# A change to a kernel

A Trainium2 kernel in raw Bass. Each change is traced through the code before it is run; then its result is given, and at the end why.

## The inputs

From the reference program:

~~~python
D_MODEL = 1024
BATCH = 1
SEQ = 256
DEPTH = 2
N_A_LAYERS = DEPTH // 2
N_B_LAYERS = DEPTH - N_A_LAYERS
DN_ALPHA = (2 * DEPTH) ** 0.25
DN_BETA = (8 * DEPTH) ** -0.25
LN_EPS = 1e-5
SSM_EXPAND = 2
SSM_D_INNER = SSM_EXPAND * D_MODEL
SSM_HEAD_DIM = 64
SSM_HEADS = SSM_D_INNER // SSM_HEAD_DIM
SSM_GROUPS = 4
SSM_STATE = 128
SSM_CONV = 4
SSM_CHUNK = 128
SSM_CONV_DIM = SSM_D_INNER + 2 * SSM_GROUPS * SSM_STATE
SSM_IN_DIM = SSM_D_INNER + SSM_CONV_DIM + SSM_HEADS
ATTN_HEAD_DIM = 64
ATTN_GROUPS = ((128, 1, 6), (512, 4, 5), (2048, 16, 5))
ATTN_HEADS = sum(g[2] for g in ATTN_GROUPS)
ATTN_WIDTH = ATTN_HEADS * ATTN_HEAD_DIM
ATTN_BLOCK = 128
N_BUCKETS = 32
MAX_DISTANCE = 2048
MOE_GROUPS = 4
MOE_EXPERTS_PER_GROUP = 8
MOE_TOP_K = 2
MOE_D_FF = 512
kernel_name = 'yoco_ssd_dilated_attn_hmoe'
~~~

The reference program's inputs, by name, type and shape:

~~~text
x: float32 [1, 256, 1024]
ssm_in_w: float32 [1, 1024, 5152]
ssm_conv_w: float32 [1, 4, 3072]
ssm_conv_b: float32 [1, 3072]
ssm_dt_bias: float32 [1, 32]
ssm_a_log: float32 [1, 32]
ssm_d: float32 [1, 32]
ssm_norm_w: float32 [1, 2048]
ssm_out_w: float32 [1, 2048, 1024]
kv_w: float32 [1024, 2048]
attn_q_w: float32 [1, 1024, 1024]
attn_o_w: float32 [1, 1024, 1024]
rel_bias: float32 [32, 16]
moe_group_w: float32 [2, 1024, 4]
moe_group_b: float32 [2, 4]
moe_expert_w: float32 [2, 4, 1024, 8]
moe_expert_b: float32 [2, 4, 8]
moe_gate_w: float32 [2, 4, 8, 1024, 512]
moe_up_w: float32 [2, 4, 8, 1024, 512]
moe_down_w: float32 [2, 4, 8, 512, 1024]
ln_g: float32 [2, 2, 1024]
ln_b: float32 [2, 2, 1024]
~~~

## The kernel

This version passes the check below. Parts that the changes do not touch are left out, as marked.

~~~python
import numpy as np
import concourse.bass as bass
from concourse import mybir
from contextlib import ExitStack
F32 = mybir.dt.float32
F32R = mybir.dt.float32r
ALU = mybir.AluOpType
ACT = mybir.ActivationFunctionType
AX = mybir.AxisListType
P = 128
D = 1024
S = 256
TB = S // P
KD = D // P
# ... lines 15 to 17 left out
G = 4
HG = NH // G
AH = 16
AGROUPS = ((0, 6), (6, 5), (11, 5))
E = 32
CAP = 64
NBLK = S // CAP
CAND = E * NBLK
NITEM = 44
assert CAND == P and NITEM >= E + (2 * S - E) // CAP + 5
# ... lines 28 to 33 stand in the diff
SCALE = HD ** -0.5
J_IN = 0
J_Z = J_IN + 6
J_OUT = J_Z + 8
# ... lines 38 to 43 stand in the diff
RC = 40
C_DTW = C_RW + 2 * KD * RC
C_LNG = C_DTW + KD * NH
C_LNB = C_LNG + 4 * KD
C_EXP = C_LNB + 4 * KD
C_THR = C_EXP + 1
C_K = C_THR + 1
C_END = C_K + 1
R_DTB, R_AL, R_DS, R_RB = 0, 32, 64, 96
R_END = R_RB + 2 * RC
def program(nc, x, xT, consts, rows, in_w, out_w, kv_w, q_w, o_w, bias_pack, gate_w, up_w, down_w,
            ln_g, ln_b, out):
    ctx = ExitStack()
    with ctx:
# ... lines 58 to 63 stand in the diff
        with nc.sbuf_tensor("split_arena", [P, arena_words], F32R) as split_arena:
            pass
        arena = ctx.enter_context(nc.sbuf_tensor("arena", [P, arena_words], F32))
        decay_rows = nc.dram_tensor("decay_rows", (NH, S), F32).ap()
        toeplitz_rows = nc.dram_tensor("toeplitz_rows", (AH, P // 4, 384), F32).ap()
        bank = [ctx.enter_context(nc.psum_tensor(f"bank{i}", [P, 512], F32)) for i in range(8)]
        top = [0]
        def take(n):
            v = arena[:, top[0]:top[0] + n]
            top[0] += n
            assert top[0] <= arena_words
            return v
        cst = take(C_END)
        row = take(R_END)
        h_at = top[0]
        h = take(TB * D).rearrange("p (t d) -> p t d", t=TB)
        hT_at = top[0]
        hT = take(KD * S).rearrange("p (k s) -> p k s", k=KD)
        lnw_at = top[0]
# ... lines 83 to 90 left out
        first_at = take(2)
        threshold = take(2)
        prior = take(64)
        folded = take(2 * RC)
        work = top[0]
# ... lines 96 to 98 left out
        y = take(TB * DI).rearrange("p (g t c) -> p g t c", g=G, t=TB)
        zs = take(2 * TB * 512).rearrange("p (b t c) -> p b t c", b=2, t=TB)
        bcT = take(8 * S).rearrange("p (k s) -> p k s", k=8)
        cbm_flat = take(TB * G * P)
        cbm = cbm_flat.rearrange("p (g c i) -> p c g i", c=TB, g=G)
        dec_flat = take(2 * HG * P)
        btok = take(G * P).rearrange("p (g n) -> p g n", g=G)
# ... lines 106 to 108 left out
        conv_at = top[0]
        conv_acc = take(2 * S).rearrange("p (b s) -> p b s", b=2)
        xcm = take(2 * S).rearrange("p (b s) -> p b s", b=2)
        xdt = arena[:, conv_at:conv_at + 4 * S].rearrange("p (c x) -> p c x", c=TB)
        dts = take(10 * TB * NH).rearrange("p (a t h) -> p a t h", a=10, t=TB)
        sq = take(512)
        stats = take(64)
        yT_high = split_arena[:, work:work + TB * DI].rearrange("p (k s) -> p k s", s=S)
        yT_low = split_arena[:, y_at:y_at + TB * DI].rearrange("p (k s) -> p k s", s=S)
        xT_high = split_arena[:, h_at:h_at + KD * S].rearrange("p (k s) -> p k s", k=KD)
# ... lines 119 to 125 stand in the diff
        silu_g = take(512)
        hid = take(512)
        hidT = take(512).rearrange("p (k c) -> p k c", k=4)
        selc = take(TB * P).rearrange("p (t c) -> p t c", t=TB)
        slot_gate = take(2)
        selT_at = top[0]
        take(S)
        yhigh_at = top[0]
        take(D)
        ylow_at = top[0]
        take(D)
# ... lines 137 to 148 stand in the diff
        top[0] = arena_words - 4096
        bias = take(AH * S).rearrange("p (h c) -> p h c", h=AH)
        top[0] = work
        qT = take(KD * S).rearrange("p (k s) -> p k s", k=KD)
        kT_at = top[0]
        kT = take(KD * S).rearrange("p (k s) -> p k s", k=KD)
        v = take(TB * D).rearrange("p (t d) -> p t d", t=TB)
# ... lines 156 to 180 stand in the diff
        w_second = [sem(f"w_second{i}") for i in range(RING)]
        piece_low = sem("piece_low")
        w_used = sem("w_used")
        w_next = sem("w_next")
# ... lines 185 to 198 left out
        st_mm, st_ready, yd_mm, yo_mm, y_gated, y_sq, y_ready = (sem(n) for n in (
            "st_mm", "st_ready", "yd_mm", "yo_mm", "y_gated", "y_sq", "y_ready"))
        yT_mm, yT_ready, yT_rest = sem("yT_mm"), sem("yT_ready"), sem("yT_rest")
        tb_mm, tb_row, tb_out, tb_in = sem("tb_mm"), sem("tb_row"), sem("tb_out"), sem("tb_in")
        var_ready, rstd_ready = sem("var_ready"), sem("rstd_ready")
        mix_mm = sem("mix_mm")
# ... lines 205 to 219 left out
        moe = [routing | {n: sem(f"moe{L}_" + n) for n in (
# ... lines 221 to 224 left out
        def in_order(eng, s):
            n = [0]
            def link(ins):
                n[0] += 1
                ins.then_inc(s, 1)
                eng.wait_ge(s, n[0])
# ... lines 231 to 233 left out
        def wide(j):
            return ring[:, j % RING, :].rearrange("p (k n) -> p k n", k=KD)
        def by_columns_down(j):
            return ring[:, j % RING, :].rearrange("p (c k n) -> p c k n", c=2, k=4)
        def by_tile(j):
            return ring[:, j % RING, :].rearrange("p (i k n) -> p i k n", i=4, k=KD)
        def tall(j):
            return ring[:, j % RING, :].rearrange("p (k n) -> p k n", k=4)
        pre = [(J_IN + i, by_tile, in_w[i].rearrange("p (i k n) -> p i k n", i=4, k=KD)) for i in range(6)]
        pre += [(J_Z + 2 * i, wide, slab(in_w, 6 + i, KD)) for i in range(4)]
        pre += [(J_OUT + 2 * i, tall, slab(out_w, i, 4)) for i in range(4)]
        mid = [(J_ATT + 2 * i, wide, slab(w, c, KD)) for i, (w, c) in enumerate((
            (kv_w, 0), (q_w, 0), (kv_w, 2), (kv_w, 3), (kv_w, 1), (q_w, 1)))]
        mid += [(J_ATT + 12 + 2 * i, tall, slab(o_w, i, 4)) for i in (0, 1)]
        def unit_buffer(u):
            kind, n = UNITS[u][:2]
            if kind == "V":
                return v[:, n % 2, (n // 2) * 512:(n // 2 + 1) * 512]
# ... lines 252 to 259 stand in the diff
                               w_split[:, i % NSPLIT, 0], ALU.subtract).then_inc(done, 1)
        @block.sync
        def _(sp):
            first_slab = pre[0][2]
            sp.dma_start(by_tile(0)[:, 0], first_slab[:, 0]).then_inc(x_in, 16)
            sp.dma_start(hT[:, :, :], xT).then_inc(x_in, 16)
            sp.dma_start(by_tile(0)[:, 1], first_slab[:, 1]).then_inc(w_next, 16)
            def load(j, shape, src, pairs=None):
                if j >= RING:
# ... lines 269 to 305 stand in the diff
                    load(j, shape, src)
                else:
# ... lines 308 to 315 stand in the diff
                sp.dma_start(out[0, t * P:(t + 1) * P, :], h[:, t, :]).then_inc(out_done, 16)
            sp.wait_ge(out_done, 16 * TB)
        def filled(eng, j, pairs=None):
            n = 16 * (j // RING + 1)
            eng.wait_ge(w_full[j % RING], n if pairs is None else pairs * 16 + n)
        def consumed(eng, base, q, before, n):
            eng.wait_ge(w_used, (q if before is None else before + q) * 12 + (2 * base + n))
        CH = SLOT // 4
# ... lines 324 to 331 stand in the diff
            n = 16 * ((j + 1) // RING) + 4 * (c + 1)
            eng.wait_ge(w_full[(j + 1) % RING], n if pairs is None else pairs * 16 + n)
            here = slice(c * CH, (c + 1) * CH)
            unit.tensor_tensor(split_ring[:, j % RING, here], ring[:, j % RING, here],
                               split_ring[:, (j + 1) % RING, here], ALU.subtract).then_inc(done, 1)
        def high_low(j, k_tiles):
            return [split_ring[:, jj % RING, :].rearrange("p (k n) -> p k n", k=k_tiles) for jj in (j + 1, j)]
        def t_bank(n):
            return 0 if n == 0 else 4
        def yo_bank(g):
            return 5 if g < G - 1 else 3
        def logit_bank(L):
            return 5 if L == 0 else 0
        def token_transposes(pe, src, first_bank, done, halves):
            for k in range(KD):
                if k % 4 == 0:
                    pe.wait_ge(halves, k // 4 + 1)
# ... lines 349 to 352 left out
                if k % 2:
                    last.then_inc(done, 1)
        @block.tensor
        def _(pe):
            mm = nc.tensor.matmul
# ... lines 358 to 361 left out
            def channel_tile(i):
# ... lines 363 to 368 left out
                else:
# ... lines 370 to 376 left out
                    for n, (w, a) in enumerate(((high, xT_high), (high, xT_low), (low, xT_high))):
                        for k in range(KD):
                            last = mm(bank[i % 2][:, 0:S], w[:, k, :], a[:, k, :], start=n == 0 and k == 0,
                                      stop=n == 2 and k == KD - 1)
                            if i % 4 == 3 and n == 0 and k == 0:
                                last.then_inc(w_used, 2)
# ... lines 383 to 422 left out
            def fold_sum(L):
                pe.wait_ge(fold_row, L + 1)
                mm(bank[3][:, 0:RC], ones, folded[:, L * RC:(L + 1) * RC], start=True, stop=True).then_inc(fold_mm, 1)
# ... lines 426 to 433 left out
            def y_transposes(g, first_bank):
                pe.wait_ge(y_ready, g + 1)
# ... lines 436 to 458 left out
            for g in range(G):
# ... lines 460 to 462 left out
                last.then_inc(w_used, 4)
# ... lines 464 to 466 left out
                mm(bank[4][:, :], btok[:, g, :], xw[:, :], start=True, stop=True).then_inc(st_mm, 1)
# ... lines 468 to 480 left out
                if g == G - 1:
                    pe.wait_ge(z_ready, G)
                mm(bank[yo_bank(g)][:, :], bcT[:, G + g, P:2 * P], stT[:, :], start=True, stop=True).then_inc(yo_mm, 1)
# ... lines 484 to 497 left out
            for i in range(8):
                last = out_block(i, range(TB))
                if i % 4 == 3:
                    last.then_inc(w_used, 4)
# ... lines 502 to 505 left out
            def last_blocks(t):
                for c in range(2):
                    for i in range(12, 16):
                        last = out_block(i, (t,), (c,))
                    last.then_inc(mix_mm, 1)
                    if t and c == 0:
                        router_logits(0, 0)
            def router_logits(L, t):
                first_bank = t_bank(2 * L) + 2 * t
                for half in range(2):
                    if t == 0:
                        pe.wait_ge(hT_a, 5 * L + half + 1)
                    else:
                        pe.wait_ge(hT_v if half else hT_a, 3 * L + 1 if half else 5 * L + 3)
# ... lines 520 to 523 left out
                last.then_inc(moe[L]["logit"], 1)
# ... lines 525 to 534 left out
            last.then_inc(w_used, 4)
            turn_normed(0, 0)
            def keep_clock(n, b):
                for i in range(n):
                    last = mm(bank[b][:, :], ident, cst[:, C_RW:C_RW + 512], start=True, stop=True)
                    if i == 0:
                        first = last
                return first
            last_blocks(1)
            keep_clock(4, 1).then_inc(w_used, 4)
# ... lines 545 to 552 left out
            def gather(m, half, wait):
                pe.wait_ge(m["sel"], wait)
                for k in range(4):
                    for t in range(TB):
                        d = (4 * half + k) * P
# ... lines 558 to 574 stand in the diff
                def second_rows(k):
                    if between:
                        between(k)
                    if k == KD // 2:
                        pe.wait_ge(moe[L]["exT_v"], q + 1)
# ... lines 580 to 586 stand in the diff
                pe.wait_ge(m["added"], q * 4 + 1)
                for t in range(TB):
                    nc.tensor.transpose(bank[7][:, t * P:(t + 1) * P], selc[:, t, :], ident)
                for t in range(TB):
                    last = mm(bank[7][:, S:S + 1], selg[:, t, :], ones[:, 0:1], start=t == 0, stop=t == TB - 1)
# ... lines 592 to 611 left out
                for c in range(2):
                    for k in range(4):
                        for e in range(2):
                            if k == 0 and c == 0:
                                filled(pe, base + 4 + e, q if before is None else before + q)
                            elif k == 0 and not following:
                                pe.wait_ge(w_second[(base + 4 + e) % RING], 16 if before is None else 32)
                            last = mm(bank[5 + c][64 * e:64 * e + 64, :], hidT[:, k, 64 * e:64 * e + 64],
                                      by_columns_down(base + 4 + e)[:, c, k, :], start=k == 0, stop=k == 3)
                            if k == 3:
                                last.then_inc(w_used, 1)
# ... lines 623 to 630 left out
            def experts(L, base, before):
# ... lines 632 to 647 left out
                pe.wait_ge(m["active"], L + 1)
                active = rt[:, 380:381]
                mm(bank[5][:, 0:1], stri, active, start=True, stop=True).then_inc(m["place"], 1)
# ... lines 651 to 672 left out
                further = further_pairs(pe, L)
# ... lines 674 to 684 left out
            def project(u):
                kind, n, j, first, last_use = UNITS[u]
# ... lines 687 to 690 left out
                for n3, (w, a) in enumerate(((w_high_, aT_high), (w_low_, aT_high), (w_high_, aT_low))):
                    if u == 0 and n3 == 2:
                        pe.wait_ge(aT_rest, 4)
                    for k in range(KD):
                        if first and n3 == 0 and k % 2 == 0:
                            pe.wait_ge(piece_low, 28 + 2 * (j - J_ATT) + k // 2 + 1)
# ... lines 697 to 704 left out
                if last_use:
                    pe.drain().then_inc(w_used, 4)
# ... lines 707 to 762 left out
            pe.drain().then_inc(w_used, 4)
            for t in range(TB):
                for c in range(2):
                    for k in range(4, KD):
                        last = o_block(k, (t,), (c,))
                    last.then_inc(mix_mm, 1)
            pe.drain().then_inc(w_used, 4)
# ... lines 770 to 776 left out
        def _(pool):
# ... lines 778 to 781 left out
            for i in range(1, 24):
# ... lines 783 to 786 left out
                if i == 8:
                    pool.wait_ge(tb_row, 1)
                    pool.dma_start(toeplitz_rows, trow.unsqueeze(1).to_broadcast([AH, P // 4, 384])).then_inc(tb_out, 16)
            def state_inputs(g):
# ... lines 791 to 797 left out
                T(xw.rearrange("p (r c) -> p r c", r=HG), xtok[:, g, 0, :].rearrange("p (r c) -> p r c", r=HG),
                  dts[:, 7, 0, heads].unsqueeze(2).to_broadcast([P, HG, HD]), ALU.mult).then_inc(xw_ready, 1)
            state_inputs(0)
            for g in range(G):
                if g:
                    pool.wait_ge(y_gated, g)
                for t in range(TB):
                    T(xd[:, t, :].rearrange("p (r c) -> p r c", r=HG),
                      xtok[:, g, t, :].rearrange("p (r c) -> p r c", r=HG),
                      row[:, R_DS + g * HG:R_DS + (g + 1) * HG].unsqueeze(2).to_broadcast([P, HG, HD]),
# ... lines 808 to 810 left out
                if g + 1 < G:
                    state_inputs(g + 1)
                st = stats[:, g * TB:(g + 1) * TB]
                pool.wait_ge(var_ready, g + 1)
                T(st, st, minus_half, ALU.pow).then_inc(rstd_ready, 1)
# ... lines 816 to 828 stand in the diff
                    low_chunk(pool, nc.gpsimd, piece_low, J_ATT + 2 * (i // 4), i % 4, pairs0[0])
            def scale_shift(n, t, turned):
                pool.wait_ge(ln_in, 32 * (n + 1))
                pool.wait_ge(hT_mm, turned)
# ... lines 833 to 837 left out
            for n, st in enumerate((lnst, lnst, lnst2, lnst)):
                if n == 1:
                    pool.wait_ge(moe[0]["route"], 1)
# ... lines 841 to 846 left out
                for t in range(TB):
                    pool.wait_ge(var_ready, G + TB * n + t + 1)
# ... lines 849 to 862 left out
        def _(act):
# ... lines 864 to 889 left out
            def seed(i):
# ... lines 891 to 893 left out
                A(conv_acc[:, i % 2, :], bank[i % 2][:, 0:S], ACT.Identity, scale=cw(chan[i], 3),
                  bias=cst[:, C_CB + chan[i]:C_CB + chan[i] + 1]).then_inc(ch_seed, 1)
# ... lines 896 to 905 left out
            def dt_steps():
# ... lines 907 to 911 left out
                A(dts[:, 1, :, :], dts[:, 1, :, :], ACT.Ln, bias=1.0).then_inc(dt_b, 1)
# ... lines 913 to 961 left out
            act.wait_ge(tb_out, 16)
            load_decays(1)
            def yT_copy(g, first_bank):
                act.wait_ge(yT_mm, g + 1)
                for i in range(4 * g, 4 * g + 4):
                    A(yT_high[:, i, :], bank[first_bank + (i % 4) // 2][:, (i % 2) * S:(i % 2 + 1) * S], ACT.Copy,
                      scale=cst[:, C_NW + i:C_NW + i + 1]).then_inc(yT_ready, 1)
            for g in range(G):
                for c in range(4):
                    high_chunk(act, J_Z + 2 * (g + 1), c)
                act.wait_ge(w_used, 2 * (J_Z + 2 * g + 2))
# ... lines 973 to 1000 left out
            def copy_turned(L, t, half):
                act.wait_ge(hT_mm, 8 * L + 2 * t + half + 1)
                A(hT[:, 4 * half:4 * half + 4, t * P:(t + 1) * P],
                  bank[t_bank(2 * L) + 2 * t + half][:, :].rearrange("p (k s) -> p k s", k=4), ACT.Copy).then_inc(hT_a, 1)
# ... lines 1005 to 1038 left out
            def experts(L, base, before):
                m = moe[L]
                act.wait_ge(m["gsub"], L + 1)
                ge = rt[:, 64:72]
                A(ge, ge, ACT.Exp).then_inc(m["gexp"], 1)
                act.wait_ge(m["dsub"], L + 1)
                A(rt[:, 72:74], rt[:, 72:74], ACT.Exp).then_inc(m["dexp"], 1)
                copy_exT(m, 1)
                act.wait_ge(m["turned"], L + 1)
                A(tablesT, bank[6][:, :], ACT.Copy).then_inc(m["turnedc"], 1)
                act.wait_ge(h_ready, L * 2 + 1)
                A(yacc[:, :, :], h[:, :, :], ACT.Copy, scale=ALPHA).then_inc(m["added"], 1)
                act.wait_ge(m["route"], L + 1)
                further = further_pairs(act, L)
                with act.Fori(0, further) as q:
                    expert_pair(m, base, q, before, True)
                expert_pair(m, base, further, before, False)
                return further + 1
# ... lines 1057 to 1113 left out
        def _(dve):
# ... lines 1115 to 1126 left out
            def dt_end():
                dve.wait_ge(dt_b, 3)
                link(V.tensor_tensor(dts[:, 8, :, :], dts[:, 8, :, :], dts[:, 1, :, :], ALU.add))
                V.scalar_tensor_tensor(dts[:, 2, :, :], dts[:, 8, :, :], -1.0,
                                       dts[:, 9, 0:1, :].to_broadcast([P, TB, NH]), ALU.mult,
                                       ALU.mult).then_inc(dt_ready, 1)
                dve.wait_ge(tb_mm, 1)
                V.tensor_tensor(trow[:, :], bank[7][0:AH, 0:384], bp[0:AH, 384:768], ALU.add).then_inc(tb_row, 1)
            def fold_router(L):
                w = cst[:, C_RW + L * KD * RC:C_RW + (L + 1) * KD * RC].rearrange("p (k c) -> p k c", k=KD)
                gain = cst[:, C_LNG + 2 * L * KD:C_LNG + (2 * L + 1) * KD]
                shift = cst[:, C_LNB + 2 * L * KD:C_LNB + (2 * L + 1) * KD]
                product = shifted[L]
                link(times(product, w, shift.unsqueeze(2).to_broadcast([P, KD, RC])))
                link(V.tensor_reduce(folded[:, L * RC:(L + 1) * RC], product.rearrange("p k c -> p c k"), AX.X, ALU.add))
                times(w, w, gain.unsqueeze(2).to_broadcast([P, KD, RC])).then_inc(fold_row, 1)
            def fold_bias(L):
                dve.wait_ge(fold_mm, L + 1)
                V.tensor_tensor(folded[:, L * RC:(L + 1) * RC], bank[3][:, 0:RC],
                                row[:, R_RB + L * RC:R_RB + (L + 1) * RC], ALU.add)
# ... lines 1147 to 1153 stand in the diff
                                            ALU.mult, ALU.add))
                link(V.max(best, score))
                link(V.max_index(idx[:, 16:24], best, score))
                link(V.tensor_copy(at, idx[:, 16:24]))
                link(V.tensor_tensor(same[:, 0:1], at[:, 0:1], at[:, 1:2], ALU.is_equal))
# ... lines 1159 to 1170 stand in the diff
                for c in range(TB):
                    times(xdt[:, c, :].rearrange("p (r x) -> p r x", r=HG),
                          xtok[:, g, c, :].rearrange("p (r x) -> p r x", r=HG),
                          dts[:, 8, c, g * HG:(g + 1) * HG].unsqueeze(2).to_broadcast([P, HG, HD]))
                dve.wait_ge(dec_exp, g + 1)
                by_head = decays[g % 2].rearrange("p (r s) -> p r s", r=HG)
                times(by_head, by_head, cbm_flat[:, g * S:(g + 1) * S].unsqueeze(1).to_broadcast([P, HG, S])
# ... lines 1178 to 1228 left out
            for g in range(G):
# ... lines 1230 to 1251 left out
                ins.then_inc(y_ready, 1)
# ... lines 1253 to 1255 left out
            def column_sums(st, src, t, c):
                at = (t * 2 + c) * 6
# ... lines 1258 to 1262 left out
            def normalise(n, src, st, t):
                dve.wait_ge(rstd_ready, G + TB * n + t + 1)
                V.tensor_scalar(h[:, t, :], src[:, t, :], st[:, 24 + 2 * t:25 + 2 * t], st[:, 28 + t:29 + t],
                                ALU.subtract, ALU.mult).then_inc(xn_ready, 1)
            def mix_norm(n, mix, st):
                if n:
                    dve.wait_ge(h_ready, n)
                for t in range(TB):
                    for c in range(2):
                        dve.wait_ge(mix_mm, (n // 2 * TB + t) * 2 + c + 1)
# ... lines 1273 to 1277 left out
            def last_norm():
                dve.wait_ge(ln_in, 32 * 4)
                for t in range(TB):
                    link(V.scalar_tensor_tensor(h[:, t, :], yacc[:, t, :], lnst[:, 24 + 2 * t:25 + 2 * t],
                                                lnw[:, 0, :], ALU.subtract, ALU.mult))
                    dve.wait_ge(rstd_ready, G + TB * 3 + t + 1)
# ... lines 1284 to 1289 left out
            def copy_hT():
# ... lines 1291 to 1298 left out
                for i in range(4):
# ... lines 1300 to 1303 left out
                    two = slice(2 * i, 2 * i + 2)
# ... lines 1305 to 1310 left out
            def select(m, r):
                V.tensor_tensor(sel.rearrange("p t (e c) -> p t e c", e=2), slots(2), r,
                                ALU.is_equal).then_inc(m["sel"], 1)
            def select_slots(m, q):
                sc = selc.rearrange("p t (e c) -> p t e c", e=2)
                V.tensor_tensor(sc, slots(2), of_pair(rank_item, q), ALU.is_equal).then_inc(m["end"], 1)
# ... lines 1317 to 1363 left out
            def experts(L, base, before):
                m = moe[L]
                T = V.tensor_tensor
                r3 = lambda a, n, w: rt[:, a:a + 2 * n].rearrange("p (t e) -> p t e", t=TB)
                mask = r3(0, E, 0)
                ge = r3(64, 4, 0)
                dd = rt[:, 72:74].rearrange("p (t e) -> p t e", t=TB)
                lg = r3(80, RC, 0)
# ... lines 1372 to 1378 left out
                oh1 = r3(264, 8, 0)
                pr = r3(280, 2, 0)
                rr = r3(284, 1, 0)
                gt = r3(300, E, 0)
# ... lines 1383 to 1389 stand in the diff
                       folded[:, L * RC:(L + 1) * RC].unsqueeze(1).to_broadcast([P, TB, RC]), ALU.add))
                ix = idx[:, 0:16].rearrange("p (t e) -> p t e", t=TB)
                for t in range(TB):
                    link(V.max(gtop[:, t, :], lg[:, t, 0:8]))
                    link(V.max_index(ix[:, t, :], gtop[:, t, :], lg[:, t, 0:8]))
                T(ge, lg[:, :, 0:4], gtop[:, :, 0:1].to_broadcast([P, TB, 4]), ALU.subtract).then_inc(m["gsub"], 1)
                link(V.tensor_scalar(fi, ix, 1.0, None, ALU.add))
                link(T(goh, iota[:, 0:4].unsqueeze(1).to_broadcast([P, TB, 4]),
                       fi[:, :, 0:1].to_broadcast([P, TB, 4]), ALU.is_equal))
                link(T(tmp, lg[:, :, 8:RC].rearrange("p t (g e) -> p t g e", g=G),
                       goh.unsqueeze(3).to_broadcast([P, TB, G, 8]), ALU.mult))
# ... lines 1401 to 1406 left out
                i8 = iota[:, 0:8].unsqueeze(1).to_broadcast([P, TB, 8])
                link(T(oh0, i8, fi[:, :, 0:1].to_broadcast([P, TB, 8]), ALU.is_equal))
                link(T(oh1, i8, fi[:, :, 1:2].to_broadcast([P, TB, 8]), ALU.is_equal))
                link(T(sl, oh0, oh1, ALU.add))
                T(mask.rearrange("p t (g e) -> p t g e", g=G), goh.unsqueeze(3).to_broadcast([P, TB, G, 8]),
                  sl.unsqueeze(2).to_broadcast([P, TB, G, 8]), ALU.mult).then_inc(m["mask"], 1)
# ... lines 1413 to 1415 left out
                for i, e in enumerate(guess):
                    ins = T(sel[:, :, i * CAP:(i + 1) * CAP], iota.unsqueeze(1).to_broadcast([P, TB, CAP]),
                            gt[:, :, bass.ds(e, 1)].to_broadcast([P, TB, CAP]), ALU.is_equal)
                ins.then_inc(m["sel"], 1)
                active = rt[:, 380:381]
                T(active, bank[4][:, 2 * E:2 * E + 1], threshold[:, L:L + 1], ALU.is_gt).then_inc(m["active"], 1)
                for b in range(NBLK):
                    V.tensor_scalar(tables[:, 0, :, b * E:(b + 1) * E], gt, -1.0 * CAP * b, None, ALU.add)
# ... lines 1424 to 1430 left out
                link(T(oh0, oh0, pr[:, :, 0:1].to_broadcast([P, TB, 8]), ALU.mult))
                link(T(oh1, oh1, pr[:, :, 1:2].to_broadcast([P, TB, 8]), ALU.mult))
                link(T(oh0, oh0, oh1, ALU.add))
                for b in range(NBLK):
                    ins = T(tables[:, 1, :, b * E:(b + 1) * E].rearrange("p t (g e) -> p t g e", g=G),
                            goh.unsqueeze(3).to_broadcast([P, TB, G, 8]),
# ... lines 1437 to 1443 stand in the diff
                dve.wait_ge(m["listed"], L + 1)
                link(V.tensor_copy(small[0:1, L, 0:NITEM], bank[5][0:1, 64:64 + NITEM]))
                taken = bank[5][0:1, 130:128 + NITEM].rearrange("p (i two) -> p i two", two=2)
                link(V.tensor_reduce(cnt[0:1, 5:6], taken[:, :, 0], AX.X, ALU.add))
                link(V.tensor_copy(small[0:1, L, NITEM:NITEM + 1], cnt[0:1, 5:6]))
                V.tensor_copy(cnt[:, 6:7], cnt[:, 0:1]).then_inc(m["route"], 1)
# ... lines 1450 to 1454 left out
                further = further_pairs(dve, L)
# ... lines 1456 to 1460 left out
                with dve.Fori(0, further) as q:
                    expert_pair(m, base, q, before, True)
# ... lines 1463 to 1474 left out
                V.tensor_copy(unit_buffer(u), bank[u % 2][:, 0:512 if UNITS[u][0] == "V" else S]
                              ).then_inc(att["ev_v"], 1)
# ... lines 1477 to 1492 left out
            dve.wait_ge(tb_in, 64)
# ... lines 1494 to 1507 left out
            dve.wait_ge(att["prob"], AH - 1)
# ... lines 1509 to 1516 left out
            dve.wait_ge(att["prob"], AH)
# ... lines 1518 to 1534 left out
            for i in range(4):
                b = bank[4 + i][:, :].rearrange("p (k s) -> p k s", k=2)
                two = slice(2 * i, 2 * i + 2)
# ... lines 1538 to 1542 left out
                V.tensor_tensor(oT_low[:, two, :], b, oT_high[:, two, :], ALU.subtract).then_inc(att["oTl"], 1)
# ... lines 1544 to 1551 left out
UNITS = [("K", i, J_ATT, i == 0, i == 3) for i in range(4)]
# ... lines 1553 to 1569 left out
        for _ in range(2 if u == 10 else 1):
# ... lines 1571 to 1587 left out
def kernel(**inputs):
# ... lines 1589 to 1602 left out
    expert_in = lambda w: ca(w.reshape(2 * E, KD, P, 512).transpose(0, 2, 1, 3)).reshape(2, E, P, SLOT)
# ... lines 1604 to 1611 left out
        np.eye(P, dtype=f), (k[:, None] <= k[None]).astype(f), (k[:, None] < k[None]).astype(f),
# ... lines 1613 to 1638 left out
~~~

## The check

Each version is built for the chip and then run in the instruction-level simulator with its race detector on. The run must end, and the outputs must be finite and agree with the reference within bounds. A version can fail by a data race, a semaphore race, a deadlock, NaN or inf, wrong values, a read of memory that it has not written, or a refusal by the build. The simulator fills memory that was never written with NaN and refuses most reads of bytes that still belong to an earlier tile.

## Change 1, to the kernel above

~~~diff
--- before.py
+++ after.py
@@ -28,6 +28,7 @@
 RING = 6
 SLOT = 4096
 NSPLIT = 3
+C_WORK = 8146
 WARM = 15
 ALPHA = 4.0 ** 0.25
 EPS = 1e-5
@@ -38,6 +39,7 @@
 J_MOE0 = J_OUT + 8
 J_ATT = J_MOE0
 J_MOE1 = J_ATT + 16
+PLACE = {J_MOE0: ((0, 2), (1, 3), (4, 5)), J_MOE1: ((2, 0), (3, 1), (4, 5))}
 C_CW, C_CB, C_NW = 0, 96, 120
 C_ID, C_TRI, C_STRI, C_ONE, C_IOTA = 136, 264, 392, 520, 648
 C_RW = C_IOTA + 64
@@ -58,6 +60,12 @@
         def sem(name):
             return ctx.enter_context(nc.semaphore(name))
         arena_words = 28400
+        with nc.sbuf_tensor("four_slots", [P, 4, SLOT], F32):
+            with nc.sbuf_tensor("reach_gate", [P, 2 * SLOT + C_WORK + SLOT], F32) as reach_gate:
+                pass
+        with nc.sbuf_tensor("five_slots", [P, 5, SLOT], F32):
+            with nc.sbuf_tensor("reach_up", [P, SLOT + C_WORK + 2 * SLOT], F32) as reach_up:
+                pass
         with nc.sbuf_tensor("split_ring", [P, RING, SLOT], F32R) as split_ring:
             pass
         ring = ctx.enter_context(nc.sbuf_tensor("ring", [P, RING, SLOT], F32))
@@ -119,7 +127,7 @@
         xT_low = split_arena[:, lnw_at:lnw_at + KD * S].rearrange("p (k s) -> p k s", k=KD)
         w_split = split_arena[:, y_at:y_at + NSPLIT * 2 * D].rearrange("p (b a k c) -> p b a k c",
                                                                        b=NSPLIT, a=2, k=KD)
-        top[0] = work
+        top[0] = work + 2 * SLOT
         sel = take(TB * P).rearrange("p (t c) -> p t c", t=TB)
         selg = take(TB * P).rearrange("p (t c) -> p t c", t=TB)
         exT = take(KD * P).rearrange("p (k c) -> p k c", k=KD)
@@ -137,12 +145,15 @@
         yacc = take(TB * D).rearrange("p (t d) -> p t d", t=TB)
         rank_item = take(TB * NITEM).rearrange("p (t i) -> p t i", t=TB)
         gate_item = take(TB * NITEM).rearrange("p (t i) -> p t i", t=TB)
+        lnst = take(64)
+        top[0] = max(top[0], arena_words - 4096)
+        routing_at = top[0]
         tables = take(2 * TB * CAND).rearrange("p (a t c) -> p a t c", a=2, t=TB)
         tablesT = take(2 * TB * P)
         is_item = take(NITEM)
         rt = take(1400)
-        lnst = take(64)
         moe_top = top[0]
+        assert work == C_WORK and moe_top <= arena_words - 1600 and routing_at >= arena_words - 4096
         selT = split_arena[:, selT_at:selT_at + S]
         y_high = split_arena[:, yhigh_at:yhigh_at + D]
         y_low = split_arena[:, ylow_at:ylow_at + D]
@@ -156,25 +167,25 @@
         osb = take(TB * D).rearrange("p (t d) -> p t d", t=TB)
         oT_at = top[0]
         take(KD * S)
+        lnst2 = take(64)
         scb = take(2 * 384).rearrange("p (b c) -> p b c", b=2)
         pT = take(2 * 384).rearrange("p (b c) -> p b c", b=2)
         am = take(12 * 32).rearrange("p (a q h) -> p a q h", a=12, q=2)
-        lnst2 = take(64)
         aT_high = split_arena[:, top[0]:top[0] + KD * S].rearrange("p (k s) -> p k s", k=KD)
         take(KD * S)
         aT_low = split_arena[:, hT_at:hT_at + KD * S].rearrange("p (k s) -> p k s", k=KD)
         oT_high = split_arena[:, oT_at:oT_at + KD * S].rearrange("p (k s) -> p k s", k=KD)
         oT_low = split_arena[:, kT_at:kT_at + KD * S].rearrange("p (k s) -> p k s", k=KD)
-        assert top[0] <= arena_words - 4096 and moe_top <= arena_words - 4096
+        assert top[0] <= arena_words - 4096
         small = ctx.enter_context(nc.sbuf_tensor("small", [P, 2, NITEM + 1], mybir.dt.int32))
         idx = ctx.enter_context(nc.sbuf_tensor("idx", [P, 32], mybir.dt.uint32))
-        first = ctx.enter_context(nc.sbuf_tensor("first", [P, 2, 2], mybir.dt.int32))
+        first = ctx.enter_context(nc.sbuf_tensor("first", [P, 2, 4], mybir.dt.int32))
         decays = [arena[:, hT_at:hT_at + KD * S], dec_flat]
         def dec_view(g):
             return decays[g % 2].rearrange("p (r c i) -> p r c i", r=HG, c=TB)
         acs_rows = sq[0:NH, 0:S]
         shifted = [a.rearrange("p (k c) -> p k c", k=KD)
-                   for a in (cbm_flat[:, 0:KD * RC], cbm_flat[:, KD * RC:2 * KD * RC])]
+                   for a in (cbm_flat[:, 0:KD * RC], arena[:, arena_words - 1600:arena_words - 1600 + KD * RC])]
         bp = dec_flat[0:32, 0:384 * 2 + AH]
         trow = dec_flat[0:AH, 1024:1024 + 384]
         w_full = [sem(f"w_full{i}") for i in range(RING)]
@@ -252,8 +263,16 @@
             return (kT if kind == "K" else qT)[:, n, :]
         def further_pairs(eng, L):
             return eng.value_load(small[0:1, L, NITEM:NITEM + 1], min_val=3, max_val=NITEM // 2 - 3)
-        def first_two(eng, L):
-            return [eng.value_load(first[0:1, L, i:i + 1], min_val=0, max_val=E - 1) for i in range(2)]
+        def guesses(eng, L, n):
+            return [eng.value_load(first[0:1, L, i:i + 1], min_val=0, max_val=E - 1) for i in range(n)]
+        def slab_at(base, kind, e):
+            return base + PLACE[base][kind][e]
+        def two_homes(eng, kind, q):
+            away = 2 * SLOT + C_WORK
+            at = (q & 1) * away
+            if not isinstance(q, int):
+                at = eng.snap(at, min_val=0, max_val=away)
+            return (reach_gate, reach_up)[kind][:, bass.ds(at, SLOT)]
         def split_low(eng, unit, i, done):
             eng.wait_ge(w_high, i)
             unit.tensor_tensor(w_split[:, i % NSPLIT, 1], by_tile(J_IN + i // 4)[:, i % 4],
@@ -269,37 +288,49 @@
                     n = j - RING + 1
                     sp.wait_ge(w_used, 2 * n if pairs is None else pairs * 12 + (2 * n + 1))
                 sp.dma_start(shape(j), src).then_inc(w_full[j % RING], 16)
-            def load_kind(L, base, q, experts, kind, halves=False, first=False):
+            def fetch(L, expert, kind, home, done, here=slice(0, SLOT)):
                 w = (gate_w, up_w, down_w)[kind]
+                sp.dma_start(home, w[L, bass.ds(expert, 1), :, here].rearrange("e p x -> p (e x)")).then_inc(done, 16)
+            def first_pair(L, base, before, experts):
+                for j, kind, e in sorted((slab_at(base, kind, e), kind, e) for kind in range(3) for e in range(2)):
+                    sp.wait_ge(w_used, before * 12 + 2 * (j - RING + 1))
+                    fetch(L, experts[e], kind, ring[:, j % RING, :], w_full[j % RING])
+            def slab_of_pair(L, base, before, q, kind, e, expert, halves=False):
+                j = slab_at(base, kind, e)
                 for half in range(2 if halves else 1):
                     here = slice(half * SLOT // 2, (half + 1) * SLOT // 2) if halves else slice(0, SLOT)
-                    for e in range(2):
-                        j = base + 2 * kind + e
-                        last_half = half if halves else 1
-                        free = 2 * (2 * kind + e + 1) if first else 4 * kind + 2 * last_half + e + 1
-                        sp.wait_ge(w_used, q * 12 + (2 * (base - RING) + free))
-                        src = w[L, bass.ds(experts[e], 1), :, here].rearrange("e p x -> p (e x)")
-                        sp.dma_start(ring[:, j % RING, here], src).then_inc((w_second if half else w_full)[j % RING], 16)
+                    last_half = half if halves else 1
+                    sp.wait_ge(w_used, (q + before) * 12 + (2 * (base - RING) + 4 * kind + 2 * last_half + e + 1))
+                    fetch(L, expert, kind, ring[:, j % RING, here], (w_second if half else w_full)[j % RING], here)
+            def ahead(L, base, before, q, kind, expert):
+                j = slab_at(base, kind, 0)
+                home = two_homes(sp, kind, q)
+                sp.lower_ap_dma(home)
+                sp.wait_ge(w_full[j % RING], (q + before) * 16 + 16 * (j // RING))
+                fetch(L, expert, kind, home, w_full[j % RING])
             def load_moe(L, base, before):
                 sp.wait_ge(moe[L]["first"], L + 1)
-                guess = first_two(sp, L)
-                for kind in range(3):
-                    load_kind(L, base, before, guess, kind, first=True)
+                guess = guesses(sp, L, 3)
+                first_pair(L, base, before, guess)
+                sp.wait_ge(mix_mm, 2 * TB * (L + 1))
+                for kind in range(2):
+                    ahead(L, base, before, 1, kind, guess[2])
                 sp.wait_ge(moe[L]["route"], L + 1)
                 further = further_pairs(sp, L)
-                def experts(p):
-                    return [sp.value_load(small[0:1, L, bass.ds(p * 2 + 2 + i, 1)], min_val=0, max_val=E - 1)
-                            for i in range(2)]
-                second = experts(0)
-                for kind in range(3):
-                    load_kind(L, base, before + 1, second, kind, halves=kind < 2)
+                def expert(i):
+                    return sp.value_load(small[0:1, L, i], min_val=0, max_val=E - 1)
+                def rest_of_pair(q, two, next_first=None, edge=None):
+                    for kind in range(2):
+                        slab_of_pair(L, base, before, q, kind, 1, two[1], halves=edge == "first")
+                        if next_first is not None:
+                            ahead(L, base, before, q + 1, kind, next_first)
+                    for e in range(2):
+                        slab_of_pair(L, base, before, q, 2, e, two[e], halves=edge == "last")
+                rest_of_pair(1, [expert(slice(2, 3)), expert(slice(3, 4))], expert(slice(4, 5)), "first")
                 with sp.Fori(1, further - 1) as p:
-                    e = experts(p)
-                    for kind in range(3):
-                        load_kind(L, base, p + (before + 1), e, kind)
-                last = experts(further - 1)
-                for kind in range(3):
-                    load_kind(L, base, further + before, last, kind, halves=kind == 2)
+                    rest_of_pair(p + 1, [expert(bass.ds(p * 2 + (2 + i), 1)) for i in range(2)],
+                                 expert(bass.ds(p * 2 + 4, 1)))
+                rest_of_pair(further, [expert(bass.ds(further * 2 + i, 1)) for i in range(2)], None, "last")
                 return further + (before + 1)
             for j, shape, src in pre:
                 if j:
@@ -308,8 +339,14 @@
                     sp.dma_start(by_tile(0)[:, 2:4], src[:, 2:4]).then_inc(w_full[0], 16)
                     sp.dma_start(cst[:, :], consts).then_inc(c_in, 16)
             pairs0 = load_moe(0, J_MOE0, 0)
-            for j, shape, src in mid:
+            for n, (j, shape, src) in enumerate(mid):
                 load(j, shape, src, pairs0)
+                if n == 1:
+                    sp.wait_ge(tb_out, 16)
+                    for b in range(4):
+                        skewed = bass.AP(tensor=toeplitz_rows.tensor, offset=toeplitz_rows.offset + P - 1 - b,
+                                         ap=[[380, P // 4], [P // 4 * 384, AH], [1, S]])
+                        sp.dma_start(bias[bass.ds(b, P // 4, 4), :, :], skewed).then_inc(tb_in, 16)
             load_moe(1, J_MOE1, pairs0)
             for t in range(TB):
                 sp.wait_ge(h_final[t], 1)
@@ -324,8 +361,8 @@
         def high_chunk(act, j, c, pairs=None):
             if c == 0:
                 filled(act, j, pairs)
-                n = j + 1 - RING + 1
-                act.wait_ge(w_used, 2 * n if pairs is None else pairs * 12 + 2 * n)
+                n = 2 * (j + 1 - RING + 1) + (4 if j == J_ATT else 0)
+                act.wait_ge(w_used, n if pairs is None else pairs * 12 + n)
             nc.scalar.activation(split_ring[:, (j + 1) % RING, c * CH:(c + 1) * CH],
                                  ring[:, j % RING, c * CH:(c + 1) * CH], ACT.Copy).then_inc(w_full[(j + 1) % RING], 4)
         def low_chunk(eng, unit, done, j, c, pairs=None):
@@ -558,17 +595,20 @@
                         last = mm(bank[half][:, k * P:(k + 1) * P], h[:, t, d:d + P], sel[:, t, :],
                                   start=t == 0, stop=t == TB - 1)
                 last.then_inc(m["gathered"], 1)
-            def expert_in(base, q, before, first, out_bank, halves, between=None):
+            def expert_in(base, q, before, kind, out_bank, halves, between=None):
+                home = two_homes(pe, kind, q)
                 for k in range(KD):
                     if between:
                         between(k)
                     for e in range(2):
+                        j = slab_at(base, kind, e)
                         if k == 0:
-                            filled(pe, base + first + e, q if before is None else before + q)
-                        if k == KD // 2 and halves:
-                            pe.wait_ge(w_second[(base + first + e) % RING], 16 if before is None else 32)
-                        last = mm(bank[out_bank][64 * e:64 * e + 64, :], exT[:, k, 64 * e:64 * e + 64],
-                                  wide(base + first + e)[:, k, :], start=k == 0, stop=k == KD - 1)
+                            filled(pe, j, q if before is None else before + q)
+                        if k == KD // 2 and halves and e:
+                            pe.wait_ge(w_second[j % RING], 16 if before is None else 32)
+                        w = wide(j)[:, k, :] if e else home[:, k * 512:(k + 1) * 512]
+                        last = mm(bank[out_bank][64 * e:64 * e + 64, :], exT[:, k, 64 * e:64 * e + 64], w,
+                                  start=k == 0, stop=k == KD - 1)
                         if k % 4 == 3:
                             last.then_inc(w_used, 1)
             def gate(L, base, q, before, halves=False, between=None):
@@ -580,7 +620,7 @@
                 pe.wait_ge(moe[L]["exT_a"], q + 1)
                 expert_in(base, q, before, 0, 2, halves, second_rows)
             def up(L, base, q, before, halves=False):
-                expert_in(base, q, before, 2, 3, halves)
+                expert_in(base, q, before, 1, 3, halves)
             def expert_pair(L, base, q, before, following, halves=False):
                 m = moe[L]
                 pe.wait_ge(m["slot_sel"], q + 1)
@@ -816,13 +856,6 @@
             for i in (1, 2):
                 for c in range(4):
                     low_chunk(pool, nc.gpsimd, piece_low, J_OUT + 2 * i, c)
-                if i == 1:
-                    pool.wait_ge(tb_out, 16)
-                    pool.wait_ge(y_ready, G)
-                    for b in range(4):
-                        skewed = bass.AP(tensor=toeplitz_rows.tensor, offset=toeplitz_rows.offset + P - 1 - b,
-                                         ap=[[380, P // 4], [P // 4 * 384, AH], [1, S]])
-                        pool.dma_start(bias[bass.ds(b, P // 4, 4), :, :], skewed).then_inc(tb_in, 16)
             pairs0 = [None]
             def low_chunks(chunks):
                 for i in chunks:
@@ -1147,7 +1180,7 @@
             def likely_experts(L):
                 c = R_RB + L * RC
                 score, best = prior[:, 0:E], prior[:, E:E + 8]
-                at, same = prior[:, 40:48], prior[:, 48:56]
+                at, same = prior[:, 40:48], prior[:, 48:60]
                 link(V.scalar_tensor_tensor(score.rearrange("p (g e) -> p g e", g=G),
                                             row[:, c:c + G].unsqueeze(2).to_broadcast([P, G, 8]), 16.0,
                                             row[:, c + 8:c + RC].rearrange("p (g e) -> p g e", g=G),
@@ -1159,12 +1192,18 @@
                 link(V.tensor_tensor(at[:, 1:2], at[:, 1:2], same[:, 0:1], ALU.add))
                 link(V.tensor_scalar(same[:, 1:2], at[:, 1:2], E - 0.5, -1.0 * E, ALU.is_gt, ALU.mult))
                 link(V.tensor_tensor(at[:, 1:2], at[:, 1:2], same[:, 1:2], ALU.add))
-                link(V.tensor_tensor(same[:, 2:4], at[:, 0:2], cst[:, C_K:C_K + 1].to_broadcast([P, 2]),
+                for _ in range(2):
+                    link(V.tensor_tensor(same[:, 2:4], at[:, 0:2], at[:, 2:3].to_broadcast([P, 2]), ALU.is_equal))
+                    link(V.scalar_tensor_tensor(at[:, 2:3], same[:, 2:3], same[:, 3:4], at[:, 2:3], ALU.add, ALU.add))
+                    link(V.tensor_scalar(same[:, 1:2], at[:, 2:3], E - 0.5, -1.0 * E, ALU.is_gt, ALU.mult))
+                    link(V.tensor_tensor(at[:, 2:3], at[:, 2:3], same[:, 1:2], ALU.add))
+                link(V.tensor_tensor(same[:, 4:7], at[:, 0:3], cst[:, C_K:C_K + 1].to_broadcast([P, 3]),
                                      ALU.is_equal))
-                link(V.scalar_tensor_tensor(first_at[:, L:L + 1], same[:, 3:4], 2.0, same[:, 2:3], ALU.mult, ALU.add))
+                link(V.scalar_tensor_tensor(same[:, 2:3], same[:, 5:6], 2.0, same[:, 4:5], ALU.mult, ALU.add))
+                link(V.scalar_tensor_tensor(first_at[:, L:L + 1], same[:, 6:7], 3.0, same[:, 2:3], ALU.mult, ALU.add))
                 link(V.scalar_tensor_tensor(threshold[:, L:L + 1], first_at[:, L:L + 1], 1.0e6,
                                             cst[:, C_THR:C_THR + 1], ALU.mult, ALU.add))
-                V.tensor_copy(first[:, L, :], at[:, 0:2]).then_inc(moe[L]["first"], 1)
+                V.tensor_copy(first[:, L, 0:3], at[:, 0:3]).then_inc(moe[L]["first"], 1)
             def times(out, a, b):
                 return V.scalar_tensor_tensor(out, a, 1.0, b, ALU.mult, ALU.mult)
             def decay_weights(g):
@@ -1383,7 +1422,7 @@
                 cnt = rt[:, 370:380]
                 tmp = rt[:, 400:464].rearrange("p (t g e) -> p t g e", t=TB, g=G)
                 dve.wait_ge(m["first"], L + 1)
-                guess = first_two(dve, L)
+                guess = guesses(dve, L, 2)
                 V.memset(cnt[:, 9:10], 0.0).then_inc(m["hid"], 1)
                 dve.wait_ge(m["logit"], TB * L + 2)
                 link(T(lg, bank[logit_bank(L)][:, 0:2 * RC].rearrange("p (t e) -> p t e", t=TB),
@@ -1437,7 +1476,7 @@
                             oh0.unsqueeze(2).to_broadcast([P, TB, G, 8]), ALU.mult)
                 ins.then_inc(m["table"], 1)
                 dve.wait_ge(m["place"], L + 1)
-                link(V.scalar_tensor_tensor(cnt[:, 0:1], bank[5][:, 0:1], 3.0, active, ALU.add, ALU.mult))
+                link(V.scalar_tensor_tensor(cnt[:, 0:1], bank[5][:, 0:1], 4.0, active, ALU.add, ALU.mult))
                 link(T(cnt[:, 1:2], cnt[:, 0:1], first_at[:, L:L + 1], ALU.add))
                 T(is_item, iota[:, 0:NITEM], cnt[:, 1:2].to_broadcast([P, NITEM]), ALU.is_equal).then_inc(m["item"], 1)
                 copy_exT(m, 1)
~~~

### Trace

1. Hunks in order.
- `C_WORK`, `PLACE`: where each kind and expert sits in the ring.
- `reach_gate`, `reach_up`: views that run from ring slots 4 and 5 into the arena.
- MoE layout: starts at `work + 2 * SLOT`. `lnst` moves, and the routing scratch goes into the top 4096 words, where `bias` is. New asserts.
- `lnst2` goes before `scb`. `first` widens. `shifted[1]` moves to arena words 26800..27120.
- `guesses`, `slab_at`, `two_homes`: new helpers.
- sync loads: first pair by place, `ahead` into alternating homes, the rest per pair. The `bias` DMAs come to sync inside `mid`.
- `high_chunk`: wait +4 at `J_ATT`. PE `expert_in`: e0 reads the home. Pool loses the `bias` block.
- DVE: third guess, `first_at` with 3, placement base 4.0.

2. Addresses. `J_MOE0` = 6+8+8 = 22 and `J_MOE1` = 38. For base 22, gate e0 is j=22 (slot 4), up e0 j=23 (slot 5), gate e1 slot 0, up e1 slot 1, down slots 2 and 3. For base 38, gate e0 is j=40 (slot 4), up e0 j=41 (slot 5), gate e1 slot 2, up e1 slot 3, down slots 0 and 1. So e0 always meets the start of its view. With `away = 2*SLOT + C_WORK`, gate's odd home is arena `work..work+4096` (slots 4 and 5 skipped). Up's starts one slot later, at `work+4096..work+8192`. Both views hold `away + SLOT` words. The arena is allocated straight after the ring.

3. Space. `ring` 24576 + arena 28400 words = 211904 bytes. `small` is 360, `idx` 128, `first` 32: 212424 in all, against about 212,800. It fits, with about 400 bytes for padding. MoE buffers from 8146+8192 = 16338: 256+256+1024+512+512+512+256+2+256+1024+1024+2048+88+88+64 = 7922, so they end at 24260. `routing_at` = 24304. Plus 512+512+44+1400 = 26772, below 26800. The new asserts hold provided `work` is 8146. The printed takes give 1675+176+2048+2048+148 = 6095, and lines 83 to 90 hold the remainder.

4. Is the first pair's ring load safe? `first_pair` waits for `before*12 + 2*(j-5)`: j=22 needs 34, j=27 needs 44. These are the old thresholds per j. For layer 1, j=40 needs 70 plus the pairs, which is slab 34's last use.

5. Can `ahead` overtake a reader or mix increments? Layer 0, pair 1: `w_full[4]` has 48 from j=4,10,16 and 64 after pair 0. `ahead` waits 1*16+16*3 = 64, then adds 16. PE's `filled` for pair 1 wants 80. One DMA at a time is outstanding on that semaphore. For pair 2, `slab_of_pair(q=1, kind 0, e=1)` first waits 12+32+4 = 48 = 44+4, all four gate increments of pair 0, so home 0 is free. Up waits 8 likewise. A middle pair q repeats this with q-1, and the last pair passes no `next_first`. In program order the e1 slab wait precedes every such `ahead`.

6. Halves. In pair 1 the first half of gate e1 waits +2, when both experts have passed k=3; the second half waits +4. In the last pair, down half 0 waits +9 and +10, which are c=0 of e0 and e1. `w_second` in layer 0: slots 0,1 (gate/up e1) and 2,3 (down). In layer 1: slots 2,3, then 0,1. Thus 16 and then 32, as PE asks with `16 if before is None else 32`. `if ... halves and e` skips e0, which now comes whole.

7. Does the handover to `mid` collide with the last pair? `J_ATT` into slot 4 waits 12p+35, three increments of that pair: gate e0 finished. `high_chunk(J_ATT)` writes slot 5, which is now up e0, finished at seven. Its wait is now 36+4 = 40, eight increments. Slot 0 (`J_ATT+2`) waits seven, past gate e1's fourth. Slot 1 (the high chunk) waits 40, eight, where up e1 ends. Slot 2 waits 11 and slot 3 waits 12, the last down increments of e0 and e1. With the added 4 this wait covers slot 5 by itself.

8. `bias` now overlaps `tables`, `tablesT`, `is_item` and `rt`. Its DMAs follow `load(J_ATT+2)`, so seven increments of the final pair have passed, long after `route`, and per-pair selection uses `rank_item` at 24020 and above but below 24304. `lnst` sits at 24196..24260, also outside. Four DMAs of 16 give the 64 that DVE awaits through `tb_in`. Removing the pool's `y_ready` wait loses nothing for these bytes, since sync has passed MoE 0. Some DVE pair lines are left out, so any late read of `rt` cannot be checked.

9. Odd homes over old data. In layer 0, `work..work+8192` appears to be `yT_high` and the 4096 words at `y_at` (lines 96 to 98 left out). `mix_mm >= 4` comes from the last `out_block` matmuls, and MATMULs complete in program order per the Trainium skill's TensorE page, so yT is dead. In layer 1 the range is exactly `qT`, `kT`, `v`, `osb`. `mix_mm >= 8` follows the last o-projection, whose inputs are `oT_high` and `oT_low` (in `kT`).
Could DVE's `mix_norm` still read `osb` as its `mix` argument? That would race with up's prefetch at 12242..16338. The call lines are left out. The oT copies come from banks 4..7 in transposed shape, which suggests `osb` is the token-major attention output feeding PE transposes. This remains the open risk.

10. `lnst2` at 18386..18450 falls on `hid`. Norm 2 reads it before h, routing and gather, which precede any `hid` write through DVE, PE and their semaphores. `aT_high` at 20370..22418 touches the front of `yacc` t=0, but its data comes from transposes of the normalised t=0, after DVE read that row. `shifted[1]` must miss live SSM words; its caller is left out.

11. Guesses. Distinctness: at = 5,6,5 goes to 6 then 7; 5,4,4 goes to 5 then 6; 32 wraps to 0 through the 31.5 test. `same` has 12 columns, 48..60 of 64, and index 6 fits. The third guess gets position 3, others 4 upward, so item 2 is `guess[2]`, matching `ahead(..., 1, kind, guess[2])`. With m empty guesses, items are at most 32+floor((480+m)/64) = 39, hence `further` at most 19 = `NITEM//2-3`. At least 8 items give 3. Loop p=1 handles q=2 with items 4,5 and next 6; p=further-2 names item 2*further. The sequence is consistent.

12. Operands: `(q & 1) * away` is snapped within 0..away, and an int q stays static. The fp32 DMA from sync has no cast. DVE's `scalar_tensor_tensor` takes [P,1] scalars in F32, and `link` waits between dependent steps, as a same-engine read-after-write requires.

13. The printed counts close everywhere. The riskiest new access is layer 1's `ahead` over `v`/`osb`, closed for PE readers by `sp.wait_ge(mix_mm, 2 * TB * (L + 1))`; an unseen DVE read that nothing orders before it would make it a data race. On the printed lines the forecast is a pass.

Verdict before the run: it passes the check (chance of passing: 67 in 100).

### Result

The version read memory that it had not written, or went out of bounds.

~~~text
RuntimeError: Attempt to read data for sbuf tensor reach_gate (id: 7) accessed memory that's potentially conflicting with
  - ring (line 71, 
~~~

## Trying a fix

The message, cut after `ring (line 71, `, refuses a read through `reach_gate` because its bytes still belong to `ring`. For pair 0, `slab_at` puts gate e0 at j=22, slot 4, and up e0 at j=23, slot 5. `first_pair` fills both through `ring[:, j % RING, :]`, yet the change makes `expert_in` read e0 through `home`, whose offset at q=0 is 0: the same bytes under `reach_gate` and `reach_up`. Elsewhere writer and reader agree: `ahead` writes e0's homes, while e1 and down use `ring` on both sides. A repair can give pair 0's e0 slabs their reader's name. Writing them through `two_homes` does so for gate and up in both layers; a `ring` read cannot serve one instruction whose q also selects an arena home.

~~~diff
--- before.py
+++ after.py
@@ -295,5 +295,6 @@
                 for j, kind, e in sorted((slab_at(base, kind, e), kind, e) for kind in range(3) for e in range(2)):
                     sp.wait_ge(w_used, before * 12 + 2 * (j - RING + 1))
-                    fetch(L, experts[e], kind, ring[:, j % RING, :], w_full[j % RING])
+                    home = two_homes(sp, kind, 0) if kind < 2 and e == 0 else ring[:, j % RING, :]
+                    fetch(L, experts[e], kind, home, w_full[j % RING])
             def slab_of_pair(L, base, before, q, kind, e, expert, halves=False):
                 j = slab_at(base, kind, e)
~~~

Every e0 gate and up slab is now written and read under one name, and offset 0 gives the same addresses as before. Waits, semaphore counts and the space total stay as they were. After the experts, `mid` refills slots 4 and 5 through `ring` and `split_ring` before reading them. The remaining risk is a fault the early stop hid: a DVE read of `osb`, or the moved `shifted[1]` and `bias`, whose users are partly left out. Chance of passing: 77 in 100.

The patched version passed the check.

The run confirms that matching the names on the first pair's loads removes the refusal, and that no fault was hidden behind it under this check; the patched version was not run on a chip. The patch moves the same bytes to the same addresses under the same waits, so it only quiets the ownership check. It gives up nothing: the early fetches and alternating homes stay.

The try's clause that a `ring` read cannot serve rests on PE calls that are left out. `halves` is fixed at build time, and pair 0 cannot share it with pair 1, whose loads alone among the two post `w_second`. This points to instructions of pair 0's own with a fixed q, where a `ring` read may also have served (not run).

## Why change 1 failed

The check's text and the message together give the rule: most reads of bytes that still belong to one tensor are refused under another's name, even where that other name covers the same address. The passing kernel read `wide(...)`, a view of `ring`, after writing `ring`. By the code's addresses and the `w_full` wait, a chip would have found the right weights: only the checker objects (not run).

The trace in hindsight. Step 4 went wrong by stopping short: "Is the first pair's ring load safe?" was answered with `w_used` thresholds alone. It did not ask which name the load writes and which name PE reads. Step 2 had shown that "e0 always meets the start of its view", and equal addresses were treated as enough.

Step 13's "The printed counts close everywhere" speaks of counts only, and its choice of riskiest access, layer 1's `ahead` over `v`/`osb`, was wrong, as was its forecast of a pass. Step 9's worry about `osb` is not a fault that appeared: the patched version leaves those lines alone and passes. The slots of step 2 and the `w_full` values of step 5 hold.

To carry over. When a change adds an overlapping SBUF name and moves reads or writes to it, match every read to its last writer by name as well as address, including the first trip that a separate prologue such as `first_pair` loads.
